# A change to a kernel

A Trainium2 kernel in raw Bass. Each change is traced through the code before it is run; then its result is given, and at the end why.

## The inputs

From the reference program:

~~~python
D_MODEL = 1024
BATCH = 1
SEQ = 256
DEPTH = 2
F32 = jnp.float32
RMS_EPS = 1e-6
NEG = -1e30
N_ATTN_HEADS = 8
ATTN_HEAD_DIM = 64
ATTN_WIDTH = N_ATTN_HEADS * ATTN_HEAD_DIM
REL_BUCKETS = 32
REL_MAX_DIST = 1024
SSD_HEADS = 24
SSD_HEAD_DIM = 64
SSD_INNER = SSD_HEADS * SSD_HEAD_DIM
SSD_GROUPS = 4
SSD_STATE = 128
SSD_CONV = 4
SSD_CHUNK = 128
SSD_XBC = SSD_INNER + 2 * SSD_GROUPS * SSD_STATE
SWA_KV_HEADS = 2
SWA_WINDOW = 128
SWA_BLOCK = 128
GDN_HEADS = 12
GDN_HEAD_DIM = 128
GDN_INNER = GDN_HEADS * GDN_HEAD_DIM
GDN_CONV = 4
GDN_CHUNK = 64
MOBA_BLOCK = 256
MOBA_TOPK = 3
MOBA_QBLOCK = 128
FFN_DIM = 2816
FFN_CONV = 3
MIX_WIDTH = SSD_INNER + ATTN_WIDTH
AB_SIZES = (SSD_INNER, SSD_XBC, SSD_HEADS, ATTN_WIDTH, SWA_KV_HEADS * ATTN_HEAD_DIM, SWA_KV_HEADS * ATTN_HEAD_DIM)
AB_COLS = sum(AB_SIZES)
AB_SPLITS = tuple(int(v) for v in np.cumsum(AB_SIZES)[:-1])
CD_COLS = sum(CD_SIZES)
CD_SPLITS = tuple(int(v) for v in np.cumsum(CD_SIZES)[:-1])
~~~

The reference program's inputs, by name, type and shape:

~~~text
x: float32 [1, 256, 1024]
c: float32 [1, 1024]
rel_bias: float32 [32, 8]
norm_w: float32 [2, 4, 1024]
ada_w: float32 [2, 1024, 6144]
ada_b: float32 [2, 6144]
ab_w_in: float32 [1, 1024, 4888]
ab_w_out: float32 [1, 2048, 1024]
ssd_conv_w: float32 [1, 4, 2560]
ssd_conv_b: float32 [1, 2560]
ssd_dt_bias: float32 [1, 24]
ssd_a_log: float32 [1, 24]
ssd_d: float32 [1, 24]
ssd_norm_w: float32 [1, 1536]
swa_sinks: float32 [1, 8]
cd_w_in: float32 [1, 1024, 7704]
cd_w_out: float32 [1, 2048, 1024]
gdn_conv_w: float32 [1, 4, 4608]
gdn_dt_bias: float32 [1, 12]
gdn_a_log: float32 [1, 12]
gdn_norm_w: float32 [1, 128]
ffn_w_up: float32 [2, 1024, 5632]
ffn_conv_w: float32 [2, 3, 5632]
ffn_conv_b: float32 [2, 5632]
ffn_w_down: float32 [2, 2816, 1024]
~~~

## The kernel

This version passes the check below. Parts that the changes do not touch are left out, as marked.

~~~python
from contextlib import ExitStack
import numpy as np
import concourse.bass as bass
from concourse import mybir
F32 = mybir.dt.float32
F32R = mybir.dt.float32r
ACT = mybir.ActivationFunctionType
ALU = mybir.AluOpType
AX = mybir.AxisListType
ds = bass.ds
P = 128
D_MODEL, SEQ = 1024, 256
# ... lines 13 to 21 left out
XBC_T, ZT, GQ_T, MIX_T = 20, 12, 36, 16
def layout():
    parts, n = {}, 0
    for name, count in (("dt0", 1), ("conv0", XBC_T), ("q0", 4), ("k0", 1), ("v0", 1), ("z0", ZT), ("out0", MIX_T),
                        ("up0", 2 * FT), ("down0", FT), ("dt1", 1), ("conv1", GQ_T), ("q1", 4), ("k1", 4), ("v1", 4),
                        ("z1", ZT), ("out1", MIX_T), ("up1", 2 * FT), ("down1", FT)):
# ... lines 28 to 51 left out
def constants():
# ... lines 53 to 64 left out
    for lv in range(LEVELS):
        b = 1 << lv
        m = (s // (2 * b) == t // (2 * b)) & (s // b % 2 == 0) & (t // b % 2 == 1)
        c[:, CST["level"] + lv * GC:CST["level"] + (lv + 1) * GC] = m
# ... lines 69 to 83 left out
def build(nc, w_dram, ada_dram, x_dram, prm_dram, row_dram, cst_dram, bucket_dram, rel_dram, scratch, out_dram):
    with ExitStack() as ctx:
# ... lines 86 to 127 left out
        zs = sb("zs", [P, ZT, SEQ], at=arena + 36 * KB)
# ... lines 129 to 158 left out
        y_ssd = sb("y_ssd", [P, ZT, SEQ], at=at_lo)
        y_sq = sb("y_sq", [P, 2, 3, SEQ], at=arena + 64 * KB)
        y_mix = sb("y_mix", [P, ZT, SEQ], at=arena)
# ... lines 162 to 225 left out
        g_decay_mm, g_diff, g_decay, g_gram_mm, g_gram = (
            sem(n) for n in ("gdn_decay_mm", "gdn_diff", "gdn_decay", "gdn_gram_mm", "gdn_gram"))
        i_off, i_y_mm, i_y, i_y_bd, i_z_mm, i_zt_mm, i_inv, i_bd = (
# ... lines 229 to 245 left out
        def bank_id(n):
            name = next(q for q, (n0, cnt) in PARTS.items() if n0 <= n < n0 + cnt)
            if name == "z1":
# ... lines 249 to 251 left out
        before = {n: max((m for m in freed if m < n and bank_id(m) == bank_id(n)), default=None) for n in freed}
# ... lines 253 to 285 left out
        last_copy = {q: freed[PARTS[q][0] + PARTS[q][1] - 1][1] for q in ("k0", "v0", "z0", "k1", "v1", "z1")}
# ... lines 287 to 324 left out
            def stream(n0, end):
                if end - n0 >= 4:
                    with sp.Fori(0, (end - n0) // 4) as i:
                        for j in range(4):
                            load_w(n0 + j, i)
                for n in range(n0 + (end - n0) // 4 * 4, end):
                    load_w(n)
# ... lines 332 to 422 left out
        def _(pe):
# ... lines 424 to 464 left out
            def project(name, some=None, done=0):
                n0 = PARTS[name][0]
                def step(k, i, j):
                    if isinstance(k, int) and k < done:
                        return
                    n = n0 + j
                    if before[n] is not None:
                        s, at, per = freed[before[n]]
                        pe.wait_ge(s, 4 * per * i + at)
                    for a in range(2):
                        pe.wait_ge(w_split, 8 * i + 2 * n + a + 1)
                        hi, lo, _ = w_half(n, a)
                        for q in range(4):
                            t = 4 * a + q
                            for p_, (u, v) in enumerate(((hi, h_hi), (hi, h_lo), (lo, h_hi))):
                                last = mm(banks[n][:, 0:SEQ], u[:, q], v[:, t], t == 0 and p_ == 0, t == 7 and p_ == 2)
                        last.then_inc(w_used, 1)
                    if name[:-1] == "conv" and isinstance(k, int) and k == 1:
                        turn_dt(int(name[-1]))
                    ada_with(name, k)
                if some is None:
                    units(pe, name, step)
                else:
                    for k in some:
                        step(k, 0, k)
            def project_values(some):
                n0, cnt = PARTS["v1"]
                for k in some:
# ... lines 493 to 559 left out
            def attention(layer):
# ... lines 561 to 578 left out
                if layer == 0:
                    project("z0", some=(0,))
                    for m in range(3):
                        ada_unit(22 + 2 * m, PB[3])
                        ada_unit(23 + 2 * m, PB[3])
                        if m < 2:
                            project("z0", some=(m + 1,))
# ... lines 586 to 631 left out
            def ssd():
# ... lines 633 to 655 left out
                project("z0", some=(3,))
# ... lines 657 to 662 left out
                for n in range(12):
                    b, h0 = n // 6, 4 * (n % 6)
                    if n >= 2:
                        pe.wait_ge(d_decay, n - 1)
                    for q in range(4):
                        col = S("da", 24 * b + h0 + q, 1)
                        last = mm(AB[n % 2][:, q * P:q * P + P], bc(col, P, P), C("triu"))
                    last.then_inc(d_decay_mm, 1)
                    if n < 8:
                        project("z0", some=(4 + n,))
                    for m in ((24 + n,) if n in (6, 7) else (16 + 2 * n, 17 + 2 * n) if n >= 8 else ()):
                        ada_unit(m, PB[3])
                    if n:
                        ssd_outputs(n - 1)
                ssd_outputs(11)
                for g in range(SSD_G):
                    pe.wait_ge(d_sq, g + 1)
                    for k in range(3):
                        last = column_sums(AB[0], y_sq[:, g % 2, k], 2 * g, g == 0 and k == 0, g == 3 and k == 2)
                    last.then_inc(d_sum, 1)
                pe.wait_ge(d_inv, 1)
                for g in range(SSD_G):
                    last = spread_rows(PB[g // 2][:, (g % 2) * SEQ:(g % 2 + 1) * SEQ], S("group_inv", 2 * g, 2))
                    if g % 2:
                        last.then_inc(d_spread, 1)
            def stacks(out, a, b, m):
                for q in range(8):
                    for j in range(2):
                        last = mm(out[j * GC:j * GC + GC, q * GC:q * GC + GC], a(8 * m + q)[:, j * GC:j * GC + GC], b(8 * m + q))
                return last
            def lengths(n):
                pe.wait_ge(n_sq, n + 1)
                for q in range(2):
                    last = column_sums(PB[2], g_sq[:, n % 3, q], 4 * n + 2 * q, n == 0 and q == 0, n == 11 and q == 1)
                last.then_inc(n_sum, 1)
            def unit_lengths():
                pe.wait_ge(n_inv, 1)
                pe.wait_ge(bias_ready, 2)
                for n in range(12):
                    if n >= 4:
                        pe.wait_ge(n_unit, n - 3)
                    for q in range(2):
                        last = spread_rows(AB[n % 4][:, q * SEQ:q * SEQ + SEQ], S("l2_inv", 4 * n + 2 * q, 2))
                    last.then_inc(n_spread, 1)
                pe.wait_ge(gate_ready, 2)
                either = [bc(C("same_chunk", j * GC, 1), P, P) for j in range(2)]
                for q, summed in enumerate([C("triu_chunk"), C("same_chunk")] + either):
                    last = mm(PB[2][:, 24 * q:24 * q + 24], summed, S("da", 0, 24))
                last.then_inc(g_cum_mm, 1)
                pe.wait_ge(n_unit, 12)
            def gdn():
                pe.wait_ge(g_cum, 1)
                for n in range(6):
                    if n >= 2:
                        pe.wait_ge(g_decay, n - 1)
                    for q in range(4):
                        last = mm(PB[n % 2][:, q * P:q * P + P], bc(S("da", 4 * n + q, 1), P, P), C("triu_chunk"))
                    last.then_inc(g_decay_mm, 1)
                pe.wait_ge(n_unit, 12)
                for n in range(6):
                    if n >= 4:
                        pe.wait_ge(k_copied, n - 3)
                    for q in range(4):
                        b, h = (4 * n + q) // GH, (4 * n + q) % GH
                        last = pe.transpose(AB[n % 4][:, q * P:q * P + P], conv1[:, 12 + h, b * P:b * P + P], C("ident"))
                    last.then_inc(k_turned, 1)
                pe.wait_ge(k_copied, 6)
                for m in range(3):
                    for w, rhs in ((0, 12), (1, 0)):
                        bank = 2 * m + w
                        if bank >= 4:
                            pe.wait_ge(g_gram, bank - 3)
                        for q in range(8):
                            b, h = (8 * m + q) // GH, (8 * m + q) % GH
                            for j in range(2):
                                t = slice(b * P + j * GC, b * P + j * GC + GC)
                                last = mm(AB[bank % 4][j * GC:j * GC + GC, q * GC:q * GC + GC], conv1[:, 12 + h, t],
                                          conv1[:, rhs + h, t])
                        last.then_inc(g_gram_mm, 1)
                of, iv, it = (lambda s: off_bd[:, s]), (lambda s: inv[:, s]), (lambda s: inv_t[:, s])
                it_bd, sy, sy_bd = (lambda s: inv_t_bd[:, s]), (lambda s: step_y[:, s]), (lambda s: step_y_bd[:, s])
# ... lines 744 to 760 stand in the diff
                            stacks(BANKS[3 + m], it_bd, sy, m).then_inc(i_z_mm, 1)
                        pe.wait_ge(i_y_bd, at)
                        stacks(BANKS[m], sy_bd, it, m).then_inc(i_zt_mm, 1)
                pe.wait_ge(i_inv, 3 * LEVELS)
                pe.wait_ge(g_scaled, 4)
                def ks(n):
                    c, g = SCAN[n]
                    if not c:
                        return
                    pe.wait_ge(c_state, 3 * (c - 1) + g + 1)
                    if n >= 4:
                        pe.wait_ge(c_resid, n)
                    for q in range(4):
                        h = 4 * g + q
                        last = mm(BANKS[0][(c % 2) * GC:(c % 2) * GC + GC, q * GD:q * GD + GD],
                                  conv1[:, 12 + h, c * GC:c * GC + GC], state[:, h])
                    last.then_inc(c_ks_mm, 1)
                def tr(n):
                    c, g = SCAN[n]
                    b, r = c // 2, slice((c % 2) * GC, (c % 2) * GC + GC)
                    pe.wait_ge(c_resid, n + 1)
                    if n >= 2:
                        pe.wait_ge(c_vnew, n - 1)
                    for q in range(4):
                        h = 4 * g + q
                        last = mm(BANKS[2 + n % 2][r, q * GD:q * GD + GD], inv_t[:, b * GH + h], resid[:, c % 2, n % 2, q])
                    last.then_inc(c_tr_mm, 1)
                def ou(n):
                    c, g = SCAN[n]
                    b, r = c // 2, slice((c % 2) * GC, (c % 2) * GC + GC)
                    pe.wait_ge(c_vnew, n + 1)
                    if n >= 2:
                        pe.wait_ge(c_o, n - 1)
                    for q in range(4):
                        h = 4 * g + q
                        o = BANKS[4 + n % 2][r, q * GD:q * GD + GD]
                        if c:
                            mm(o, conv1[:, h, c * GC:c * GC + GC], state[:, h], True, False)
                        last = mm(o, attn_t[:, b * GH + h], v_new[:, c % 2, g, q], not c, True)
                    last.then_inc(c_o_mm, 1)
                    if c == 3:
                        return
                    if n >= 2:
                        pe.wait_ge(c_state, n - 1)
                    for q in range(4):
                        last = mm(BANKS[6 + n % 2][:, q * GD:q * GD + GD], k_tok[:, b, 4 * g + q], v_new[:, c % 2, g, q])
                    last.then_inc(c_u_mm, 1)
                for n in range(len(SCAN) + 2):
                    if n < len(SCAN):
                        ks(n)
                    if 0 <= n - 1 < len(SCAN):
                        tr(n - 1)
                    if n >= 2:
                        ou(n - 2)
                for n, (g, b) in enumerate(OUT_STEPS):
                    pe.wait_ge(o_scaled, n + 1)
                    if n >= 3:
                        pe.wait_ge(o_mixed, n - 2)
                    for q in range(4):
                        last = pe.transpose(PB[1 + n % 3][:, q * P:q * P + P], o_tok[:, b, 4 * g + q], C("ident"))
                    last.then_inc(o_turned, 1)
            pe.wait_ge(in_landed[0], 16)
            pe.wait_ge(in_landed[1], 16)
            for g in range(PRM_G):
                last = pe.transpose(PB[g // 4][:, (g % 4) * P:(g % 4 + 1) * P], prm_rows[:, g, :], C("ident"))
            last.then_inc(prm_turned, 1)
            pe.wait_ge(c_ready, 1)
            for m in range(16):
                if m not in ADA_SUMMED:
                    ada_unit(m, PB[3], first=m == 0)
                elif m % 2 == 0:
                    ada_sums(m, PB[3])
                if m == 9:
                    turn_x(0, 0, range(4))
                    turn_x(0, 1, range(4))
            pe.wait_ge(in_landed[4], 32)
            pe.wait_ge(rel_ones, 1)
            for v in range(2):
                last = mm(PB[1 + v][0:AH, 0:384], rel[0:33, :], bucket[0:33, v, :])
            last.then_inc(vec_mm, 1)
            pe.wait_ge(vec_copied, 1)
            project_first(PARTS["dt0"][0], 0)
            project("conv0")
            bias_tiles(0)
            pe.wait_ge(conv_taps, 3 * XBC_T)
            project("q0")
            project("k0")
            project("v0")
# ... lines 849 to 855 left out
            project("up0", done=1)
# ... lines 857 to 861 left out
            project("conv1")
            bias_tiles(1)
            pe.wait_ge(conv_taps, 3 * (XBC_T + GQ_T))
            for k in range(4):
                project("q1", some=(k,))
                lengths(2 * k)
                lengths(2 * k + 1)
            for k in range(4):
                project("k1", some=(k,))
# ... lines 871 to 881 left out
            project("up1", done=1)
            accumulate(3, g_ready, FT, lambda k: k)
        @block.scalar
        def _(act):
# ... lines 886 to 899 left out
            def stream(name, before=None, after=None, some=None):
                n0, cnt = PARTS[name]
                def step(k, i, j):
                    n = n0 + j
                    if name in POSTS:
                        if isinstance(k, int) and k == cnt - 1:
                            return
                        round_half(n + 2, 0, i)
                        round_half(n + 2, 1, i)
                        if isinstance(k, int) and k == (11 if cnt == MIX_T else 17):
                            gain_rows(POSTS.index(name))
                        return
                    round_half(n + 2, 0, i)
                    if before is not None:
                        act.wait_ge(w_used, 8 * i + 2 * n + 2)
                        act.nop(nofuse=True)
                        before(k, i, j, banks[n][:, 0:SEQ])
                    round_half(n + 2, 1, i)
                    if after is not None and j:
                        after(k - 1, i, j - 1)
                if some is None:
                    units(act, name, step)
                else:
                    for k in some:
                        step(k, 0, k)
                if after is not None:
                    after(cnt - 1, 0, cnt - 1)
# ... lines 927 to 1014 left out
            def attention(layer):
                n8 = AH * layer
                if layer:
                    stream("v1", some=(0, 1))
# ... lines 1019 to 1026 left out
                if layer == 0:
                    stream("z0", copy_z, some=(0, 1, 2))
                else:
                    stream("v1", some=(2, 3))
# ... lines 1031 to 1041 left out
                    act.activation(probs_t[:, h % 2], AB[h % 3][:, 0:384], ACT.Copy).then_inc(s_copied, 1)
                    if h % 2 == 1 and h >= 3:
                        attention_out(layer, h // 2 - 1)
                attention_out(layer, 3)
            def attention_out(layer, t):
                act.wait_ge(s_out, AH * layer + 2 * t + 2)
                act.activation(a_hi[:, 18 + t], O_BANK[t % 2][:, 0:SEQ], ACT.Copy).then_inc(s_rounded, 1)
            def gates(layer):
                n = 48 if layer == 0 else 24
                heads = (SSD_H, GH)[layer]
                act.wait_ge(gate_abs, layer + 1)
                act.activation(S("e", 0, n), S("abs", 0, n), ACT.Exp, scale=-1.0).then_inc(gate_exp, 1)
                act.activation(S("a", 0, heads), rows[:, ROW[f"a_log{layer}"]:ROW[f"a_log{layer}"] + heads], ACT.Exp).then_inc(gate_exp, 1)
                act.activation(S("be", 0, 24), S("bx", 0, 24), ACT.Exp, scale=-1.0).then_inc(gate_exp, 1)
                act.wait_ge(gate_ln, layer + 1)
                act.activation(S("ln", 0, n), S("u", 0, n), ACT.Ln).then_inc(gate_exp, 1)
            def copy_z(k, i, j, ps):
                act.activation(zs[:, k], ps, ACT.Copy).then_inc(copied, 1)
            def z_to_silu(k, i, j, ps):
                act.activation(zs[:, k], ps, ACT.Silu).then_inc(copied, 1)
            def silu_z():
                act.wait_ge(copied, last_copy["z0"])
                for g in range(4):
                    act.activation(zs[:, 3 * g:3 * g + 3], zs[:, 3 * g:3 * g + 3], ACT.Silu).then_inc(z_silu, 1)
            def ssd():
                flat = lambda ap: ap.rearrange("p a b -> p (a b)")
                def item(m, dst, width=512):
                    act.wait_ge(d_item_mm, m + 1)
                    act.activation(dst, AB[m % 4][:, 0:width], ACT.Copy).then_inc(d_item, 1)
                gates(0)
                for m in range(6):
                    item(m, xs_tok[:, m // 3, 512 * (m % 3):512 * (m % 3) + 512])
                item(6, flat(b_tok[:, :, :]))
                for b in range(NB):
                    item(7 + b, flat(cb[:, b]))
                act.wait_ge(d_cum, 1)
                act.activation(S("tail", 0, 24), S("tail", 0, 24), ACT.Exp).then_inc(d_tail, 1)
                stream("z0", copy_z, some=(3,))
                for g in range(SSD_G):
                    item(9 + g, h_in[:, 384 * g:384 * g + 384], 384)
                for n in range(12):
                    act.wait_ge(d_diff, n + 1)
                    if n >= 6:
                        act.wait_ge(d_y_mm, n - 1)
                        act.activation(flat(cexp[:, n % 2]), AB[n % 2][:, :], ACT.Exp)
                    act.activation(flat(lmat[:, n % 2]), flat(lmat[:, n % 2]), ACT.Exp).then_inc(d_decay, 1)
                    if n < 8:
                        stream("z0", copy_z, some=(4 + n,))
                silu_z()
                for g in range(SSD_G):
                    act.wait_ge(d_gated, g + 1)
                    if g >= 2:
                        act.wait_ge(d_sum, g - 1)
                    act.activation(y_sq[:, g % 2], y_ssd[:, 3 * g:3 * g + 3], ACT.Square).then_inc(d_sq, 1)
                act.wait_ge(d_sum, SSD_G)
                act.activation(S("group_rms", 0, 8), AB[0][:, 0:8], ACT.Sqrt, bias=EPS, scale=1.0 / 384).then_inc(d_root, 1)
                act.wait_ge(ada_added, 40)
                for g in range(SSD_G):
                    act.wait_ge(d_mix, g + 1)
                    act.activation(a_hi[:, 3 * g:3 * g + 3], y_mix[:, 3 * g:3 * g + 3], ACT.Copy).then_inc(d_rounded, 1)
            def square(n):
                if n >= 3:
                    act.wait_ge(n_sum, n - 2)
                act.activation(g_sq[:, n % 3], conv1[:, 2 * n:2 * n + 2], ACT.Square).then_inc(n_sq, 1)
            def lengths():
                gates(1)
                act.wait_ge(g_cum, 1)
                act.activation(S("tail", 0, 24), S("tail", 0, 24), ACT.Exp).then_inc(g_tail, 1)
                for j in range(2):
                    act.activation(S(f"tot{j}", 0, 24), S(f"tot{j}", 0, 24), ACT.Exp).then_inc(g_tot, 1)
            def gdn():
                flat = lambda ap: ap.rearrange("p a b -> p (a b)")
                for n in range(6):
                    act.wait_ge(g_diff, n + 1)
                    act.activation(flat(egc[:, 4 * n:4 * n + 4]), PB[n % 2][:, :], ACT.Exp)
                    d_ = flat(dec[:, 4 * n:4 * n + 4])
                    act.activation(d_, d_, ACT.Exp).then_inc(g_decay, 1)
                halves = (slice(0, GC), slice(GC, P))
                def transposed_bd(at, m):
                    act.wait_ge(i_inv, at)
# ... lines 1122 to 1127 stand in the diff
                for lv in range(1, LEVELS):
                    for m in range(3):
                        s8 = slice(8 * m, 8 * m + 8)
                        act.wait_ge(i_y_mm, 3 * lv + m + 1)
                        if lv < LEVELS - 1:
                            act.activation(flat(step_y[:, s8]), BANKS[m][:, :], ACT.Copy).then_inc(i_y, 1)
                        if lv == 1 and m == 0:
                            act.wait_ge(zeroed, 3)
# ... lines 1136 to 1143 stand in the diff
                for n, (c, g) in enumerate(SCAN):
                    b, r = c // 2, slice((c % 2) * GC, (c % 2) * GC + GC)
                    act.wait_ge(c_o_mm, n + 1)
                    for q in range(4):
                        act.activation(o_sq[r, b, 4 * g + q], BANKS[4 + n % 2][r, q * GD:q * GD + GD], ACT.Square,
                                       accum_out=S("o_rms", b * GH + 4 * g + q, 1, r.start, r.stop)).then_inc(o_sqd, 1)
                    act.activation(o_tok[r, b, 4 * g:4 * g + 4], BANKS[4 + n % 2][r, :].rearrange("p (a d) -> p a d", a=4),
                                   ACT.Copy).then_inc(c_o, 1)
                act.wait_ge(o_sqd, 48)
                act.activation(S("o_rms", 0, 24), S("o_rms", 0, 24), ACT.Sqrt, bias=EPS, scale=1.0 / GD).then_inc(o_root, 1)
                for n, (g, b) in enumerate(OUT_STEPS):
                    act.wait_ge(o_mixed, n + 1)
                    act.activation(a_hi[:, 4 * g:4 * g + 4, b * P:b * P + P], o_t[:, n % 3], ACT.Copy).then_inc(o_rounded, 1)
            def key0(k, i, j, ps):
                for kv in range(2):
                    for half in range(2):
                        last = act.activation(att_k[half * AD:half * AD + AD, kv], ps[kv * AD:kv * AD + AD], ACT.Copy)
                last.then_inc(copied, 1)
            def values(k, i, j, ps):
                act.activation(v_rows[:, :], ps, ACT.Copy).then_inc(v0_copied, 1)
            def turned_values():
                act.wait_ge(v0_turned, 1)
                act.activation(att_v[:, :, 0:P], banks[PARTS["v0"][0]][:, SEQ:2 * SEQ].rearrange("p (b c) -> p b c", b=NB),
                               ACT.Copy).then_inc(copied, 1)
            def mixer(layer):
                stream(f"dt{layer}", lambda k, i, j, ps: act.activation(dt_rows[:, :], ps, ACT.Copy).then_inc(dt_copied, 1))
                conv(layer)
                for q in range(4):
                    if q == 0:
                        act.wait_ge(hankel_mm, layer + 1)
                        if layer == 0:
                            act.wait_ge(bias_vec_stored, 16)
                    last = act.activation(bias[:, 2 * q:2 * q + 2].rearrange("p a b -> p (a b)"), AB[q][:, :], ACT.Copy)
                last.then_inc(bias_ready, 1)
                query = lambda k, i, j, ps: act.activation(att_q[:, j], ps, ACT.Copy, scale=AD ** -0.5).then_inc(copied, 1)
                if layer == 0:
                    stream("q0", query)
                    stream("k0", key0)
                else:
                    act.wait_ge(conv_done, XBC_T + GQ_T)
                    square(0)
                    square(1)
                    square(2)
                    for k in range(8):
                        if k < 4:
                            stream("q1", query, some=(k,))
                        else:
                            stream("k1", copy_unit(ACT.Copy, lambda k: att_k[:, k]), some=(k - 4,))
                        for n in (2 * k + 3, 2 * k + 4):
                            if n < 12:
                                square(n)
                        if k == 6:
                            act.wait_ge(n_sum, 12)
                            act.activation(S("l2", 0, 48), PB[2][:, 0:48], ACT.Sqrt, bias=EPS).then_inc(n_root, 1)
                    lengths()
                if layer == 0:
                    stream("v0", values)
                    turned_values()
                attention(layer)
                (ssd, gdn)[layer]()
                stream(f"out{layer}")
            act.wait_ge(prm_ready, 1)
            act.wait_ge(c_zeroed, 1)
            act.activation(c_cols[:, :], prm[:, PRM["c"]:PRM["c"] + 8], ACT.Silu)
            act.activation(c_silu[:, :, C_COL], prm[:, PRM["c"]:PRM["c"] + 8], ACT.Silu).then_inc(c_ready, 1)
            pre_norm(0, PARTS["dt0"][0])
            mixer(0)
            post_norm(0)
            pre_norm(1, PARTS["up0"][0])
            up(0)
            stream("down0")
            post_norm(1)
            pre_norm(2, PARTS["dt1"][0])
            mixer(1)
            post_norm(2)
            pre_norm(3, PARTS["up1"][0])
            up(1)
            stream("down1")
            post_norm(3)
        @block.vector
        def _(dve):
# ... lines 1225 to 1249 left out
            def stream(name, work=None, after=None, some=None):
                n0, cnt = PARTS[name]
                def step(k, i, j):
                    n = n0 + j
                    halves = [lambda a=a: split_half(n + 2, a, i) for a in range(2)]
                    if name in POSTS and isinstance(k, int) and k == cnt - 1:
                        late_gains(name)
                        return
                    if name in ADA_WITH and not k_tail(name, k):
                        m, t = ADA_WITH[name] + j // 2 * 2 - 2 * (name[:-1] == "out"), 4 * (j % 2)
                        ada_term(m, t, i)
                        halves.pop(0)()
                        ada_term(m, t + 1, i)
                        halves.pop(0)()
                        ada_term(m, t + 2, i)
                        ada_term(m, t + 3, i)
                    if work is not None:
                        work(k, i, j, banks[n][:, 0:SEQ], halves)
                    for half in halves:
                        half()
                    if name == "down1" and isinstance(k, int) and k == 3:
                        read_mods(92, 96, PB[2])
                        make_gain(1, 3, 7)
                    if after is not None and j:
                        after(k - 1, i, j - 1)
                if some is None:
                    units(dve, name, step)
                else:
                    for k in some:
                        step(k, 0, k)
                if after is not None:
                    after(cnt - 1, 0, cnt - 1)
# ... lines 1282 to 1411 left out
            def attention(layer):
                n8 = AH * layer
                if layer:
                    stream("v1", some=(0, 1))
# ... lines 1416 to 1429 left out
                if layer == 0:
                    stream("z0", some=(0, 1, 2))
                else:
                    stream("v1", some=(2, 3))
# ... lines 1434 to 1464 left out
            def ssd():
# ... lines 1466 to 1479 left out
                stream("z0", some=(3,))
# ... lines 1481 to 1508 left out
                for n in range(12):
                    if n < 8:
                        stream("z0", some=(4 + n,))
                    if n < 11:
                        diff(n + 1)
                    weights(n)
                    if n:
                        outputs(n - 1)
                outputs(11)
                dve.wait_ge(d_y, 12)
                for g in range(SSD_G):
                    t = slice(3 * g, 3 * g + 3)
                    dve.wait_ge(z_silu, g + 1)
                    dve.tensor_tensor(y_ssd[:, t], y_ssd[:, t], zs[:, t], ALU.mult).then_inc(d_gated, 1)
                dve.wait_ge(d_root, 1)
                dve.reciprocal(S("group_inv", 0, 8), S("group_rms", 0, 8)).then_inc(d_inv, 1)
                for g in range(SSD_G):
                    dve.wait_ge(d_spread, g // 2 + 1)
                    for k in range(3 * g, 3 * g + 3):
                        last = dve.scalar_tensor_tensor(y_mix[:, k], y_ssd[:, k], prm[:, PRM["ssd_norm"] + k:PRM["ssd_norm"] + k + 1],
                                                        PB[g // 2][:, (g % 2) * SEQ:(g % 2 + 1) * SEQ], ALU.mult, ALU.mult)
                    last.then_inc(d_mix, 1)
                    if g:
                        mix_rest(g - 1)
                mix_rest(3)
                mark_attention(0)
            def mix_rest(g):
                dve.wait_ge(d_rounded, g + 1)
                for k in range(3 * g, 3 * g + 3):
                    dve.tensor_tensor(a_lo[:, k], y_mix[:, k], a_hi[:, k].bitcast(F32), ALU.subtract).then_inc(mix_ready, 1)
            def mark_attention(layer):
                dve.wait_ge(mix_ready, MIX_T * layer + 12)
                dve.sem_inc(mix_ready, 4)
            def lengths():
                gates(1)
                for n in range(12):
                    dve.wait_ge(n_spread, n + 1)
                    t = conv1[:, 2 * n:2 * n + 2]
                    dve.tensor_tensor(t, t, AB[n % 4][:, :].rearrange("p (a t) -> p a t", a=2), ALU.mult).then_inc(n_unit, 1)
                dve.wait_ge(g_cum_mm, 1)
                link(dve.tensor_copy(S("cum", 0, 24), PB[2][:, 0:24]))
                for j in range(2):
                    dve.tensor_copy(S(f"tot{j}", 0, 24), PB[2][:, 48 + 24 * j:72 + 24 * j])
                dve.tensor_tensor(S("tail", 0, 24), PB[2][:, 24:48], S("cum", 0, 24), ALU.subtract).then_inc(g_cum, 1)
            def gdn():
                stack = lambda ap, n: bc(ap.rearrange("p (s d) -> p s d", d=1), ap.shape[0], ap.shape[1], n)
                keep = bc(C("keep_chunk", 0, GC).rearrange("p (a d) -> p a d", a=1), P, 4, GC)
                for n in range(6):
                    dve.wait_ge(g_decay_mm, n + 1)
                    ps = PB[n % 2][:, :].rearrange("p (a d) -> p a d", a=4)
                    for j in range(2):
                        r = slice(j * GC, j * GC + GC)
                        last = dve.tensor_tensor(dec[r, 4 * n:4 * n + 4], ps[r, :, r], stack(S("cum", 4 * n, 4, r.start, r.stop), GC), ALU.subtract)
                    link(last)
                    dve.tensor_tensor(dec[:, 4 * n:4 * n + 4], dec[:, 4 * n:4 * n + 4], keep, ALU.min).then_inc(g_diff, 1)
                dve.wait_ge(g_tail, 1)
                for n in range(6):
                    dve.wait_ge(k_turned, n + 1)
                    b, h = 4 * n // GH, 4 * n % GH
                    dve.tensor_tensor(k_tok[:, b, h:h + 4], AB[n % 4][:, :].rearrange("p (a d) -> p a d", a=4),
                                      stack(S("tail", 4 * n, 4), GD), ALU.mult).then_inc(k_copied, 1)
                ident = bc(C("ident_chunk", 0, GC).rearrange("p (a d) -> p a d", a=1), P, 8, GC)
                three = lambda bank: bank[:, :].rearrange("p (a d) -> p a d", a=8)
                def off_blocks(lv, m):
                    s8 = slice(8 * m, 8 * m + 8)
                    for r in (slice(0, GC), slice(GC, P)):
                        mask = bc(C("level", lv * GC, GC, r.start, r.stop).rearrange("p (a d) -> p a d", a=1), GC, 8, GC)
                        last = dve.tensor_tensor(off_bd[r, s8, r], sys_t[r, s8], mask, ALU.mult)
                    last.then_inc(i_off, 1)
                for m in range(3):
                    s8 = slice(8 * m, 8 * m + 8)
                    dve.wait_ge(g_gram_mm, 2 * m + 1)
                    dve.wait_ge(g_decay, min(6, 2 * m + 2))
                    link(dve.tensor_tensor(sys_t[:, s8], three(AB[2 * m % 4]), dec[:, s8], ALU.mult))
                    link(dve.tensor_tensor(sys_t[:, s8], sys_t[:, s8], stack(S("beta", 8 * m, 8), GC), ALU.mult))
                    dve.sem_inc(g_gram, 1)
                    dve.wait_ge(g_gram_mm, 2 * m + 2)
                    dve.tensor_tensor(attn_t[:, s8], three(AB[(2 * m + 1) % 4]), dec[:, s8], ALU.mult).then_inc(g_gram, 1)
                    if m == 0:
                        dve.wait_ge(zeroed, 2)
                    off_blocks(0, m)
# ... lines 1590 to 1599 stand in the diff
                            s8 = slice(8 * m, 8 * m + 8)
                            dve.wait_ge(i_y_mm, m + 1)
                            dve.tensor_tensor(inv[:, s8], ident, three(BANKS[m]), ALU.subtract).then_inc(i_inv, 1)
                    if lv < LEVELS - 1:
                        for m in range(3):
                            dve.wait_ge(i_y_mm, 3 * lv + m + 1)
                            off_blocks(lv + 1, m)
                    if lv:
                        for m in range(3):
                            s8 = slice(8 * m, 8 * m + 8)
                            dve.wait_ge(i_inv, 3 * (lv - 1) + m + 1)
                            if lv < LEVELS - 1:
                                dve.wait_ge(i_z_mm, 3 * (lv - 1) + m + 1)
# ... lines 1613 to 1620 stand in the diff
                    if c == 0:
                        if n >= 2:
                            dve.wait_ge(c_tr_mm, n - 1)
                        dve.tensor_copy(resid[r, 0, n % 2], v_tok[r, b, 4 * g:4 * g + 4]).then_inc(c_resid, 1)
                    else:
                        dve.wait_ge(c_ks_mm, n - 2)
                        dve.tensor_tensor(resid[r, c % 2, n % 2], v_tok[r, b, 4 * g:4 * g + 4],
                                          BANKS[0][r, :].rearrange("p (a d) -> p a d", a=4), ALU.subtract).then_inc(c_resid, 1)
                def values(n):
                    c, g = SCAN[n]
                    b, r = c // 2, slice((c % 2) * GC, (c % 2) * GC + GC)
                    dve.wait_ge(c_tr_mm, n + 1)
                    dve.tensor_tensor(v_new[r, c % 2, g], BANKS[2 + n % 2][r, :].rearrange("p (a d) -> p a d", a=4),
                                      stack(S("beta", b * GH + 4 * g, 4, r.start, r.stop), GD), ALU.mult).then_inc(c_vnew, 1)
                def states(n):
                    c, g = SCAN[n]
                    if c == 3:
                        return
                    b, j = c // 2, c % 2
                    dve.wait_ge(c_u_mm, n + 1)
                    if c == 0:
                        dve.tensor_copy(state[:, 4 * g:4 * g + 4], BANKS[6 + n % 2][:, :].rearrange("p (a d) -> p a d", a=4)).then_inc(c_state, 1)
                        return
                    for q in range(4):
                        h = 4 * g + q
                        last = dve.scalar_tensor_tensor(state[:, h], state[:, h], S(f"tot{j}", b * GH + h, 1),
                                                        BANKS[6 + n % 2][:, q * GD:q * GD + GD], ALU.mult, ALU.add)
                    last.then_inc(c_state, 1)
                dve.wait_ge(g_tot, 2)
                dve.wait_ge(zeroed, 5)
                for n in range(len(SCAN) + 2):
                    if n < len(SCAN):
                        residual(n)
                    if 0 <= n - 1 < len(SCAN):
                        values(n - 1)
                    if n >= 2:
                        states(n - 2)
                def o_rest(n):
                    g, b = OUT_STEPS[n]
                    dve.wait_ge(o_rounded, n + 1)
                    t = slice(b * P, b * P + P)
                    dve.tensor_tensor(a_lo[:, 4 * g:4 * g + 4, t], o_t[:, n % 3], a_hi[:, 4 * g:4 * g + 4, t].bitcast(F32),
                                      ALU.subtract).then_inc(o_split, 1)
                    if b:
                        dve.wait_ge(o_split, n + 1)
                        dve.sem_inc(mix_ready, 4)
                def scale(n):
                    g, b = OUT_STEPS[n]
                    o = o_tok[:, b, 4 * g:4 * g + 4]
                    dve.tensor_tensor(o, o, stack(S("o_inv", b * GH + 4 * g, 4), GD), ALU.mult).then_inc(o_scaled, 1)
                dve.wait_ge(o_root, 1)
                link(dve.reciprocal(S("o_inv", 0, 24), S("o_rms", 0, 24)))
                dve.wait_ge(c_o, 12)
                dve.wait_ge(copied, last_copy["z1"])
                scale(0)
                scale(1)
                for n, (g, b) in enumerate(OUT_STEPS):
                    if n + 2 < len(OUT_STEPS):
                        scale(n + 2)
                    dve.wait_ge(o_turned, n + 1)
                    if n >= 3:
                        dve.wait_ge(o_split, n - 2)
                    dve.scalar_tensor_tensor(o_t[:, n % 3], PB[1 + n % 3][:, :].rearrange("p (a t) -> p a t", a=4),
                                             prm[:, PRM["gdn_norm"]:PRM["gdn_norm"] + 1],
                                             zs[:, 4 * g:4 * g + 4, b * P:b * P + P], ALU.mult, ALU.mult).then_inc(o_mixed, 1)
                    if n:
                        o_rest(n - 1)
                o_rest(5)
                mark_attention(1)
            def mixer(layer):
                stream(f"dt{layer}")
                conv(layer)
                dve.wait_ge(dt_read, layer + 1)
                stream(f"q{layer}")
                if layer:
                    stream("k1", some=(0, 1, 2))
                    dve.wait_ge(n_root, 1)
                    link(dve.reciprocal(S("l2_inv", 0, 48), S("l2", 0, 48)))
                    dve.tensor_scalar(S("l2_inv", 0, 24), S("l2_inv", 0, 24), GD ** -0.5, None, ALU.mult).then_inc(n_inv, 1)
                    stream("k1", some=(3,))
# ... lines 1701 to 1754 left out
        def _(pool):
# ... lines 1756 to 1767 left out
            pool.wait_ge(i_off, 3 * LEVELS)
# ... lines 1769 to 1777 left out
def kernel(**inputs):
# ... lines 1779 to 1791 left out
    w_stream = np.ascontiguousarray(np.concatenate(
        mixer_units(ab, ZT, XBC_T, 6, 4096, 0, 1536, 4120, None) + [unit_rows(v["ab_w_out"][0])] + ffn_units(0)
        + mixer_units(cd, ZT, GQ_T, 8, 6144, 4608, 0, 6168, 7192) + [unit_rows(v["cd_w_out"][0])] + ffn_units(1), axis=1))
# ... lines 1795 to 1814 left out
~~~

## The check

Each version is built for the chip and then run in the instruction-level simulator with its race detector on. The run must end, and the outputs must be finite and agree with the reference within bounds. A version can fail by a data race, a semaphore race, a deadlock, NaN or inf, wrong values, a read of memory that it has not written, or a refusal by the build. The simulator fills memory that was never written with NaN and refuses most reads of bytes that still belong to an earlier tile. The race detector takes semaphore waits and drains, with what follows from them, as order. Queue order serves between TensorE's matmuls and transposes, except in the row-tile case below; on another engine it does not order a compute instruction's write after an earlier compute instruction's read, whatever the distance. It also counts as data races, when nothing orders them, two engines on one PSUM bank and 32-partition quadrant, reads included; two matmuls from different row tiles of one tiling mode into one bank and quadrant; and two Pool instructions in which different Q7 cores both read or both write the same 16 partitions, the cores being counted from each operand's start partition. A wait on an engine's compute instruction covers its earlier compute instructions. Most reads of SBUF or PSUM bytes last written under another tensor's name are refused, padding included.

## Change 1, to the kernel above

~~~diff
--- before.py
+++ after.py
@@ -744,17 +744,21 @@
                 pe.wait_ge(g_decay, 6)
                 for lv in range(LEVELS):
                     for m in range(3):
-                        pe.wait_ge(i_off, 3 * lv + m + 1)
                         if lv:
+                            pe.wait_ge(i_off, 3 * lv + m + 1)
                             pe.wait_ge(i_inv, 3 * (lv - 1) + m + 1)
+                        else:
+                            pe.wait_ge(g_gram, 3)
+                            project("z1", some=((0, 1), (2,), (3,))[m])
+                            pe.wait_ge(i_off, m + 1)
                         stacks(BANKS[m], of, iv if lv else (lambda s: C("ident_chunk", 0, GC)), m).then_inc(i_y_mm, 1)
                     if not lv:
                         pe.wait_ge(g_gram, 6)
                         continue
                     for m in range(3):
                         at = 3 * (lv - 1) + m + 1
-                        if at <= ZT:
-                            project("z1", some=(at - 1,))
+                        if at + 4 <= ZT:
+                            project("z1", some=(at + 3,))
                         if lv < LEVELS - 1:
                             pe.wait_ge(i_y, at)
                             pe.wait_ge(i_bd, at)
@@ -1122,6 +1126,7 @@
                     for r in halves:
                         last = act.activation(inv_t_bd[r, 8 * m:8 * m + 8, r], inv_t[r, 8 * m:8 * m + 8], ACT.Copy)
                     last.then_inc(i_bd, 1)
+                stream("z1", z_to_silu, some=range(4))
                 act.wait_ge(zeroed, 2)
                 for m in range(3):
                     transposed_bd(m + 1, m)
@@ -1136,8 +1141,8 @@
                         for r in halves:
                             last = act.activation(step_y_bd[r, s8, r], BANKS[m][r, :].rearrange("p (a d) -> p a d", a=8), ACT.Copy)
                         last.then_inc(i_y_bd, 1)
-                        if 3 * (lv - 1) + m < ZT:
-                            stream("z1", z_to_silu, some=(3 * (lv - 1) + m,))
+                        if 3 * (lv - 1) + m + 4 < ZT:
+                            stream("z1", z_to_silu, some=(3 * (lv - 1) + m + 4,))
                     if lv < LEVELS - 2:
                         for m in range(3):
                             transposed_bd(3 * lv + m + 1, m)
@@ -1590,10 +1595,12 @@
                     mask = bc(C("level", 0, GC).rearrange("p (a d) -> p a d", a=1), P, 8, GC)
                     link(dve.tensor_tensor(inv_t[:, s8], sys_t[:, s8], mask, ALU.mult))
                     dve.tensor_tensor(inv_t[:, s8], ident, inv_t[:, s8], ALU.subtract)
+                    stream("z1", some=(m,))
                 dve.wait_ge(g_gram_mm, 6)
                 for b in range(NB):
                     t = conv1[:, 12:12 + GH, b * P:b * P + P]
                     dve.tensor_tensor(t, t, egc[:, b * GH:b * GH + GH], ALU.mult).then_inc(g_scaled, 1)
+                stream("z1", some=(3,))
                 for lv in range(LEVELS):
                     if lv == 0:
                         for m in range(3):
@@ -1613,8 +1620,8 @@
                                 dve.tensor_tensor(inv[:, s8], inv[:, s8], three(BANKS[3 + m]), ALU.subtract)
                             dve.wait_ge(i_zt_mm, 3 * (lv - 1) + m + 1)
                             dve.tensor_tensor(inv_t[:, s8], inv_t[:, s8], three(BANKS[m]), ALU.subtract).then_inc(i_inv, 1)
-                            if 3 * (lv - 1) + m < ZT:
-                                stream("z1", some=(3 * (lv - 1) + m,))
+                            if 3 * (lv - 1) + m + 4 < ZT:
+                                stream("z1", some=(3 * (lv - 1) + m + 4,))
                 def residual(n):
                     c, g = SCAN[n]
                     b, r = c // 2, slice((c % 2) * GC, (c % 2) * GC + GC)
~~~

### Trace

1. The hunks, in order.
- PE, level loop: at lv 0 it waits `g_gram` 3, projects z1 units (0,1), (2,) and (3,) for m = 0, 1, 2, then waits `i_off` m+1. For lv ≥ 1 the unit index moves from at-1 to at+3. It touches z1's banks, `w_split` and `w_used`.
- ACT before `transposed_bd`: `stream("z1", z_to_silu, some=range(4))`. It touches `zs[:, 0:4]`, `copied` and the rounded weight halves.
- ACT in the lv loop: the unit index moves by 4.
- DVE gram loop: `stream("z1", some=(m,))` as the last line of each trip m. It touches the split weight halves.
- DVE after the `g_scaled` loop: `stream("z1", some=(3,))`.
- DVE in the lv loop: the unit index moves by 4.

2. Unit coverage. PE takes 0,1 | 2 | 3 at lv 0, then at+3 for at = 1..8, which is 4..11. The guard `at + 4 <= ZT` stops at at = 8. ACT takes 0..3, then 3(lv-1)+m+4 < 12, which is 4..11. DVE takes 0, 1, 2 in the gram loop, 3 after scaling, then 4..11. Each engine visits twelve units in ascending order, so the `copied` total for z1 is unchanged. The counting closes.

3. Unit numbers. By `layout()`, with FT = 2816/128 = 22, the counts before z1 are 1+20+4+1+1+12+16+44+22 = 121, then 1+36+4+4+4 = 49. So n0 = 170. Each unit gives `w_used` two increments (`last.then_inc(w_used, 1)` for a in 0, 1). With every unit up to v1 used, `w_used` stands at 340. v1's stream prepares n+2, so units 170 and 171 are already prepared, and `project("z1", some=(0, 1))` does not need new splits.

4. What PE needs first. The gram matmuls wait `g_gram` 1 at bank 4 and 2 at bank 5, then PE waits `g_decay` 6. DVE finishes its `g_diff` loop before the gram loop, so ACT can complete `g_decay`; these waits are met. At lv 0, m 0, PE stands at `pe.wait_ge(g_gram, 3)` with no z1 matmul issued, so `w_used` stays at 340.

5. Who raises `g_gram` to 3? The printed increments are DVE's, two per trip: `dve.sem_inc(g_gram, 1)` after `sys_t`, and `.then_inc(g_gram, 1)` on `attn_t`. Trip m=0 gives 1 and 2. The third is the `sem_inc` in trip m=1. Can DVE reach trip m=1 before PE projects unit 0?

6. DVE in trip m=0. After `attn_t` (`g_gram` = 2), `off_blocks(0, 0)` (`i_off` = 1) and the seed of `inv_t`, it reaches `stream("z1", some=(0,))`. The line is indented with the loop body, so it runs before trip 1. `step(0, 0, 0)` has n = 170 and runs `split_half(172, 0, 0)` and `split_half(172, 1, 0)`. There is no `work`, and these halves are not deferred past the step.

7. ACT at the same time. After the six `g_decay` items it enters z1's stream: `round_half(172, 0, 0)`, then `act.wait_ge(w_used, 8 * i + 2 * n + 2)`, which is 342, then Silu into `zs[:, 0]`, and only then `round_half(172, 1, 0)`. So the second rounded half of unit 172 does not exist until PE has finished both halves of unit 170.

8. Does `split_half(172, 1)` depend on that rounding? Its body is left out. The printed product uses `hi, lo, _ = w_half(n, a)` with the three terms hi·h_hi, hi·h_lo and lo·h_hi. ACT rounds and DVE splits; a low part is the remainder after the high one, as `a_lo` is formed from `a_hi`. The split therefore has to follow the rounding of the same half. The two-unit lookahead also suggests that preparing 172 reuses unit 170's space, though the ring depth is not printed. The remainder dependence alone holds DVE.

9. The circle. DVE in trip 0 waits for ACT's `round_half(172, 1)`. ACT waits for `w_used` 342. PE waits for `g_gram` 3 before its first z1 matmul. `g_gram` 3 is raised by DVE in trip 1. Is there an escape on ACT? Its queue is strict FIFO, as the Trainium skill's ScalarE queue entry says, and the wait stands ahead of the second rounding in ACT's own stream. On PE the wait precedes the project call. On DVE `sem_inc` of trip 1 follows the blocked split. None opens, and no timing changes it.

10. Would the old placement have met this? There, PE's first z1 projection was in the lv = 1 section, after `g_gram` 6, and DVE's first z1 split came after the gram loop. The circle comes from the new interleaving, not from a constant in the passing code.

11. Remaining places. Unit 1 is projected under `g_gram` 3, while AB[3], which holds the second m=1 gram, is released by `g_gram` 4. Whether z1 uses AB[3] rests on `bank_id`, whose lines are left out; it stays open. `zs` at `arena + 36 * KB` spans 12 KiB and is now written before `g_scaled` has read `egc`. The address of `egc` is left out, so an overlap cannot be decided. Silu output to SBUF from a PSUM bank is legal for ScalarE. Neither place is reached, because no z1 unit is ever projected.

12. Weighing. The circle DVE (split of 172, second half) → ACT (`w_used` 342) → PE (`g_gram` 3) → DVE (trip 1) is met on every schedule, before any possible bank or `zs` conflict. Its one unprinted link is that the split waits for its rounding. The forecast is a hang in the second layer's GDN section, with PE stopped at `g_gram` 3 while the count stays at 2.

Verdict before the run: it deadlocks (chance of passing: 5 in 100).

### Result

The version deadlocked.

~~~text
DeadlockException: Deadlock detected!
simulate(): machine quiescent with 9 timeline(s) still parked — deadlock:
  Core 0: DVE waits for ACT, ACT waits for PE, PE waits for DVE.
  The program has branches, so an instruction said to be still to come may never run.
  Core 0: DVE is stuck at I-11130 (TensorTensor, kernel.py:1242): w_rounded (Sem120) is 344 and must be >= 345. ACT I-8083 (Activation, kernel.py:903) would add 1, but ACT is stuck at it; 111 more instructions would add to it.
  Core 0: ACT is stuck at I-8083 (Activation, kernel.py:903): w_used (Sem122) is 340 and must be >= 341. PE I-4271 (Matmult, kernel.py:425) would add 1, but comes 12 instructions after I-4259, where PE is stuck; 115 more instructions would add to it.
  Core 0: PE is stuck at I-4259 (EventSemaphore, just before kernel.py:425): gdn_gram (Sem225) is 2 and must be >= 3. DVE I-11139 (EventSemaphore, just before kernel.py:1591) would add 1, but comes 5 instructions after I-11130, where DVE is stuck; 3 more instructions would add to it.
  Core 0: PL is stuck at I-12079 (Memset, kernel.py:1773): gdn_scaled (Sem234) is 2 and must be >= 4. DVE I-11170 (TensorTensor, kernel.py:1602) would add 1, but comes 24 instructions after I-11130, where DVE is stuck; 1 more instruction would add to it.
  Core 0: SP is stuck at I-12128 (FusedRegOps, just before k
~~~

## Trying a fix

Step 9 found it: DVE at w_rounded 344 of 345 (first half of unit 172), ACT at w_used 340 of 341, PE at gdn_gram 2 of 3. DVE's z1 units must trail the gram loop by a trip. Step 11's AB[3] doubt, which stays open, is met by waiting for g_gram 4.

~~~diff
--- before.py
+++ after.py
@@ -749,5 +749,5 @@
                             pe.wait_ge(i_inv, 3 * (lv - 1) + m + 1)
                         else:
-                            pe.wait_ge(g_gram, 3)
+                            pe.wait_ge(g_gram, 4)
                             project("z1", some=((0, 1), (2,), (3,))[m])
                             pe.wait_ge(i_off, m + 1)
@@ -1596,10 +1596,11 @@
                     link(dve.tensor_tensor(inv_t[:, s8], sys_t[:, s8], mask, ALU.mult))
                     dve.tensor_tensor(inv_t[:, s8], ident, inv_t[:, s8], ALU.subtract)
-                    stream("z1", some=(m,))
+                    if m:
+                        stream("z1", some=(m - 1,))
                 dve.wait_ge(g_gram_mm, 6)
                 for b in range(NB):
                     t = conv1[:, 12:12 + GH, b * P:b * P + P]
                     dve.tensor_tensor(t, t, egc[:, b * GH:b * GH + GH], ALU.mult).then_inc(g_scaled, 1)
-                stream("z1", some=(3,))
+                stream("z1", some=(2, 3))
                 for lv in range(LEVELS):
                     if lv == 0:
~~~

DVE reaches g_gram 4 in trip 1 before its first z1 split, so PE projects units 0 and 1 and ACT rounds 172 and 173. Splits 172 and 173 then feed PE's units 2 and 3, and all twelve units keep their order. The wait for 4 also frees AB[3]. The remaining risk is the unprinted layout: the earlier zs writes may overlap bytes that trip 2 or the scaling still reads. That risk is moderate. Chance of passing: 77 in 100.

The patched version passed the check.

The pass confirms that the circle is gone: DVE raises `g_gram` past 3 before its first z1 split. "must trail the gram loop by a trip" is too strong: unit 0's split need only follow trip 1's `sem_inc` while PE waits for 3, or trip 1's `attn_t` while it waits for 4. Whether `AB[3]` is unit 1's bank rests on left-out lines. The wait for 4 holds unit 0 back too; no run tested it alone, and the circle did not need it. The patched version was not run on a chip.

## Why change 1 failed

The rule comes from the code and the message: an engine cannot pass a wait whose chain of waits ends in an increment placed later on its own queue. Before the change all of DVE's z1 splits came after the gram loop, so no such chain could close through `g_gram`. The waits are real semaphores in program order, and the Trainium skill's page on debugging hangs names unsatisfiable waits as a cause, so a chip would hang too (not run).

The trace in hindsight. Steps 5 and 6 decided it; step 9 names the right circle of engines, with two wrong details.

Step 7 takes ACT past the first rounding to a wait "which is 342", and steps 9 and 12 repeat that count. ACT stops at 341, inside the first rounding of unit 172. Step 9's "ACT's `round_half(172, 1)`" and step 12's "second half" are likewise wrong: 345 is 2·172 + 1, the first half.

Step 8 rested on left-out lines; the result bears out that splits wait for rounding, and that rounding 172 waits for use of 170. So step 12's "one unprinted link" is one short for the circle that ran: the rounding's wait for `w_used` 341 stands in left-out lines too. Step 3's 340 and its prepared units are confirmed. Of step 11's doubts, the early `zs` writes stand in the patched version and raised no fault. The `AB[3]` doubt was ordered away by the wait for `g_gram` 4, so that run does not show whether it was a hazard.

To carry over. When work that waits moves ahead of a semaphore increment on its own queue, or another engine's wait for such an increment moves ahead of work that this work needs, follow the waits through every engine, and check that none ends in an increment issued later on the waiting engine's own queue.
